# A change to a kernel

A Trainium2 kernel in Tile. Each change is traced through the code before it is run; then its result is given, and at the end why.

## The inputs

From the reference program:

~~~python
D_MODEL = 1024
BATCH = 1
SEQ = 256
DEPTH = 1
MLA_HEADS = 8
MLA_Q_RANK = 384
MLA_KV_RANK = 256
MLA_NOPE = 64
MLA_ROPE = 32
MLA_V = 64
ROPE_BASE = 10000.0
DIFF_HEADS = 4
DIFF_D = 64
IN_SPLITS = (MLA_Q_RANK, MLA_KV_RANK, MLA_ROPE,
             2 * DIFF_HEADS * DIFF_D, 2 * DIFF_HEADS * DIFF_D, DIFF_HEADS * 2 * DIFF_D)
IN_WIDTH = sum(IN_SPLITS)
IN_OFFSETS = tuple(int(v) for v in np.cumsum(IN_SPLITS)[:-1])
REL_BUCKETS = 32
REL_MAX_DIST = 128
MEM_LEN = 256
MEM_HEADS = 4
MEM_HEAD_DIM = D_MODEL // MEM_HEADS
D_FF = 2816
Q_BLOCK = 128
ALPHA = (2.0 * DEPTH) ** 0.25
BETA = (8.0 * DEPTH) ** -0.25
LN_EPS = 1e-5
RMS_EPS = 1e-6
DEPTH_2 = 2
HEAD_DIM = 64
N_HEADS = D_MODEL // HEAD_DIM
HEADS_A = (N_HEADS * 3) // 8
HEADS_B = N_HEADS // 4
HEADS_C = N_HEADS - HEADS_A - HEADS_B
D_A = HEADS_A * HEAD_DIM
D_B = HEADS_B * HEAD_DIM
D_C = HEADS_C * HEAD_DIM
D_MIX = D_A + D_B + D_C
D_PROJ = 2 * D_A + 2 * D_B + 3 * D_C
CONV_A_WIDTH = 31
CONV_C_WIDTH = 3
def setup_inputs(seed=0):
    out = dict(first_inputs(seed))
    for name, value in second_inputs(seed + 1).items():
        if name != "x":
            out[name + "_2"] = value
    for name, value in third_inputs(seed + 2).items():
        if name != "x":
            out[name + "_3"] = value
    return out
def setup_inputs(seed=0):
    import zlib
    import numpy as np
    out = dict(_drawn_inputs(seed))
    spreads = {}
    factors = {'q_norm_g': 8.0,
     'kv_norm_g': 8.0,
     'lam_q1': 3.017,
     'lam_k1': 4.56,
     'lam_q2': 2.973,
     'lam_k2': 4.108,
     'diff_norm_g': 3.338,
     'b_gate': 4.084,
     'norm1_g_3': 8.0,
     'q_norm_g_3': 8.0,
     'k_norm_g_3': 8.0,
     'conv_b_3': 8.0,
     'd_skip_3': 200.0,
     'ssd_norm_g_3': 8.0,
     'norm2_g_3': 8.0,
     'w_peer_q_3': 3.755,
     'peer_keys1_3': 3.769,
     'peer_keys2_3': 3.819,
     'peer_u_3': 4.098,
     'peer_v_3': 3.735}
    for name, (base, spread) in spreads.items():
        noise = np.random.default_rng([zlib.crc32(name.encode()), seed]).standard_normal(out[name].shape)
        drawn = base * np.exp(spread * noise) if base else spread * noise
        out[name] = __import__('jax').numpy.asarray(drawn.astype(out[name].dtype))
    for name, factor in factors.items():
        out[name] = (out[name] * factor).astype(out[name].dtype)
    return out
~~~

## The kernel

This version passes the check below. Parts that the changes do not touch are left out, as marked.

~~~python
import math
from contextlib import ExitStack
import numpy as np
import concourse.bass as bass
from concourse import mybir
F32 = mybir.dt.float32
F32R = mybir.dt.float32r
BF16 = mybir.dt.bfloat16
U32 = mybir.dt.uint32
AF = mybir.ActivationFunctionType
OP = mybir.AluOpType
AX = mybir.AxisListType
PSUM = bass.MemoryType.PSUM
# ... lines 14 to 24 stand in the diff
    def take(self, k=1):
        yield lambda: self.n >= k
        self.n -= k
    def put(self, k=1):
        self.n += k
class XT:
    def __init__(self, hi, lo, ready=False):
        self.p = hi, lo
        self.ev = [Event(), Event()]
        self.out = [Event(), Event()]
        if ready:
            for e in self.ev:
                e.t = 0.0
    def __getitem__(self, i):
        return self.p[i]
    def at(self, k, s=slice(None)):
        return self.p[0][:, k, s], self.p[1][:, k, s]
class LayerNorm:
    def __init__(self, K, xs, i, a, eps, T=True):
        self.K, self.xs, self.i, self.a, self.eps, self.T = K, xs, i, a, eps, T
        self.ys, self.xT = [], None
    def load(self):
        K = self.K
# ... lines 48 to 50 left out
        K, nc = self.K, self.K.nc
# ... lines 52 to 70 left out
class Gated:
    def __init__(self, K, ya):
        self.K, self.ya, self.xT = K, ya, None
    def load(self):
        pass
    def fin(self, t, acc):
        for n in range(2):
            y = self.ya[t][:, n * 512:n * 512 + 512]
            self.K.nc.vector.tensor_tensor(y, y, acc[n], op=OP.mult)
class LayerNormRms(LayerNorm):
    def __init__(self, K, xs, i, a, eps, row):
        super().__init__(K, xs, i, a, eps, False)
        self.row = row
# ... lines 84 to 91 left out
class RmsNorm:
    def __init__(self, K, xs, row, half=False, final=None, last=False, spill=None):
        self.K, self.xs, self.row, self.half, self.final, self.last, self.spill = K, xs, row, half, final, last, spill
    def load(self):
        K = self.K
# ... lines 97 to 99 left out
    def fin(self, t, acc):
        K, x = self.K, self.xs[t]
# ... lines 102 to 116 left out
        if self.spill is not None:
            K.nc.sync.dma_start(self.spill[ts(t)], x)
        K.rms_to_T(x, t, self.g, self.xT, lat)
class Kern:
# ... lines 121 to 128 stand in the diff
        if isinstance(w, (int, float)):
            return [self.now + w]
# ... lines 131 to 142 left out
    def spawn(self, gen, wait=None):
        self.tasks.append([self.cond(wait), gen])
# ... lines 145 to 160 left out
    def mm(self, out, a, b, start, stop):
        n = 1
        for s in b.shape[1:]:
            n *= s
        if b.dtype == F32:
            n = 4 * max(n, 256)
        elif b.dtype == F32R and n < 256:
            n *= 4
        self.now += max(n, 64) / 2.4
        self.nc.tensor.matmul(out, a, b, start=start, stop=stop)
    def tp(self, out, a, ident=None):
        self.now += 107
        self.nc.tensor.transpose(out, a, self.ident if ident is None else ident)
    def done(self, ev, lat):
        ev.t = self.now + lat
    def pool(self, ctx, name, bufs, **kw):
        return ctx.enter_context(self.tc.tile_pool(name=name, bufs=bufs, **kw))
    def open_base(self, ctx):
        self.const = self.pool(ctx, "const", 1)
        self.sm = self.pool(ctx, "sm", 2)
# ... lines 181 to 186 left out
        nc.gpsimd.affine_select(out=self.ident, in_=self.ident, compare_op=OP.not_equal, fill=1.0, base=0,
                                pattern=[[-1, 128]], channel_multiplier=1)
        self.c3 = 238
        self.nhalf = self.const.tile([128, 32], F32, name="nhalf")
        nc.vector.memset(self.nhalf, -0.5)
    def open_weights(self, ctx, raw=3, hi=4, lo=4):
        self.wr = self.pool(ctx, "wr", raw)
        self.wh = self.pool(ctx, "wh", hi)
        self.wl = self.pool(ctx, "wl", lo)
        self.base = self.wh, self.wl
        self.rings = [self.base]
    def more_weights(self, ctx, n, share=False):
        w = self.pool(ctx, "w2h", n), self.pool(ctx, "w2l", n)
        if share:
            self.rings = [self.base, w]
            ctx.callback(setattr, self, "rings", [self.base])
        return w
    def bank(self, shape):
        return self.ps.tile(shape, F32, name="w", tag="w")
    def t(self, shape, tag, pool=None, dt=F32, **kw):
# ... lines 207 to 212 stand in the diff
            self.rings = self.rings[1:] + [pool]
        wh, wl = pool
        eng = eng or self.one
        raw = self.wr.tile([128, 2048], F32, name="wraw", tag="wraw")
# ... lines 217 to 221 left out
            h = wh.tile([128, 1024], F32R, name="whi", tag="whi")
# ... lines 223 to 227 left out
        def get(k, c0=0, c1=cb):
            h, l = parts[k // kk]
# ... lines 230 to 235 stand in the diff
        self.mm(out, a[0], b[0], False, stop)
    def hl(self, src, hi, lo, eng=None):
        self.nc.scalar.activation(hi, src, AF.Copy)
        (eng or self.nc.vector).tensor_tensor(lo, src, hi.bitcast(F32), op=OP.subtract)
    def fm256(self, xT, w, kt=8, ncol=2):
# ... lines 241 to 246 left out
    def tm_w(self, name, nb, kt=8, kg=4, cb=512, lead=(), pool=None):
        return [self.W(self.A[name][lead + (g, nb)], kg, cb, pool) for g in range(kt // kg)]
    def tm_t(self, xT, ws, t, kt=8, cb=512):
        p = self.bank([128, 512])
        kg = kt // len(ws)
        for k in range(kt):
            self.mm3(p[:, :cb], xT.at(k, ts(t)), ws[k // kg](k % kg), k == 0, k == kt - 1)
        return p
# ... lines 255 to 257 left out
        src = self.A["rows"]
        self.nc.sync.dma_start(g, bass.AP(tensor=src.tensor, offset=src.offset + i * 1024, ap=[[0, 128], [1, n]]))
# ... lines 260 to 274 left out
    def new_xT(self, last=False):
# ... lines 276 to 279 left out
    def to_T(self, h, n, t, xT, k0=0):
# ... lines 281 to 305 left out
    def rms_to_T(self, x, t, g, xT, lat):
        rs = self.rms_rs(x)
        h = self.t([128, 1024], "hn", self.big)
        for j in range(2):
# ... lines 310 to 321 stand in the diff
        def weights(f, pool=None, eng=None):
            return [self.W(A[n][lead + (0, f)], 8, 256, pool, eng) for n in (n1, n3)]
# ... lines 324 to 331 left out
        def turn(h, t, hT):
            self.to_T(h, 2, t, hT)
# ... lines 334 to 340 stand in the diff
            for f in range(TM):
                if f == len(ws):
# ... lines 343 to 350 left out
        def up(f):
# ... lines 352 to 361 left out
            for e in h.ev:
# ... lines 363 to 381 stand in the diff
                    nxt.fin(t, acc[t])
# ... lines 383 to 393 left out
        sm = self.t([128, 16], "smx")
# ... lines 395 to 401 left out
    def scores4(self, t, nk, pool, mm, evac, halves=False):
# ... lines 403 to 419 left out
        for i, src in enumerate((P0[:, :128], P1[:, :128], P1[:, 128:256])):
# ... lines 421 to 427 left out
    def block1(self):
        nc, A = self.nc, self.A
        xT = self.new_xT()
        self.load_T(A["xT"], xT)
        xs = [self.t([128, 1024], f"x{t}", self.xp) for t in range(2)]
        def late():
            for t in range(2):
                nc.sync.dma_start(xs[t], A["x"][ts(t)])
            nc.sync.dma_start(self.cols, A["cols"])
# ... lines 437 to 454 stand in the diff
        self.nc.sync.dma_start(raw, src)
        r = raw.rearrange("p (k c) -> p k c", k=8)
        for j in range(2):
            s = (slice(None), slice(4 * j, 4 * j + 4))
# ... lines 459 to 477 stand in the diff
            gd = self.bcast(9, 128, "gd", m1)
# ... lines 479 to 485 stand in the diff
                sq = self.t([128, 1024], "sq", self.big, BF16, bufs=1)
                ms = self.t([128, 2], "ms2")
                nc.scalar.activation(sq[:, :384], ca[t][:, :384], AF.Square, scale=1.0, accum_out=ms[:, 0:1])
                nc.scalar.activation(sq[:, 384:640], ca[t][:, 384:640], AF.Square, accum_out=ms[:, 1:2])
                r1 = self.rstd(ms[:, 0:1], 1, 1.0 / 384, 1e-6)
                r2 = self.rstd(ms[:, 1:2], 1, 1.0 / 256, 1e-6, "rt")
                cn = ca[t]
                nc.vector.scalar_tensor_tensor(cn[:, :384], ca[t][:, :384], r1[:, :1], gq[:, :384],
                                               op0=OP.mult, op1=OP.mult)
                nc.vector.scalar_tensor_tensor(cn[:, 384:640], ca[t][:, 384:640], r2[:, :1], gq[:, 384:],
                                               op0=OP.mult, op1=OP.mult)
# ... lines 497 to 511 stand in the diff
                w = self.W(A["w_in_qk"][0, c], 8, 256)
                p = yield from self.fm256(xT, w)
                dst = (qd if c < 2 else kd)[:, 2 * (c % 2):2 * (c % 2) + 2]
                nc.scalar.activation(dst, p, AF.Copy)
            vd = [m1.tile([128, 512], F32, name=f"vd{t}") for t in range(2)]
            ws = self.tm_w("w_in_v", 0)
# ... lines 518 to 521 left out
            qT = m1.tile([96, 8, 256], F32, name="qT")
# ... lines 523 to 563 left out
            for j in range(2):
                w = self.W(A["w_kv_b"][0, j], 2, 512)
                for t in range(2):
                    p = self.bank([128, 4, 128])
                    pf = p.rearrange("p h d -> p (h d)")
# ... lines 569 to 573 left out
                    if j == 1:
                        self.spawn(turn(kt[t], kT, t), 1500)
# ... lines 576 to 581 stand in the diff
            def latent_attn(g):
                P = []
                for t in range(2):
                    nk = 128 * (t + 1)
                    mk = mask[:, 256 - nk:256]
                    def score(p, h):
                        self.mm(p, qT[:, 4 * g + h, ts(t)], kT[:, 4 * g + h, :nk], True, True)
# ... lines 589 to 608 left out
                def score(p, h):
                    b = slice(64 * (h % 2), 64 * (h % 2) + 64)
                    j = 2 * g + h // 2
                    self.mm(p, qd[b, j, ts(t)], kd[b, j, :nk], True, True)
# ... lines 613 to 673 left out
            for cb in range(2):
# ... lines 675 to 677 left out
                for i, w, src in ((1, wd, odT), (0, wm, oT)):
                    yield src.ev
                    for f in range(4):
                        for k in range(4):
                            self.mm3(ps[f][:, i], w(k, f * 128, f * 128 + 128), src.at(k), k == 0, k == 3)
                        if i == 0:
# ... lines 684 to 687 left out
                            nc.vector.tensor_tensor(a[:, 0], a[:, 0], a[:, 1], op=OP.add)
                            self.hl(a[:, 0], mixT[0][:, j], mixT[1][:, j])
# ... lines 690 to 696 stand in the diff
        q = []
# ... lines 698 to 705 left out
        Ssem.put(2)
        pv(2)
        yield
        pv(3)
# ... lines 710 to 720 stand in the diff
                    for kp, w in zip(grp, ws):
                        for b in range(2):
                            k = 2 * kp + b
                            self.mm3(acc[t][n], xT.at(k, ts(t)), w(b, n * 512, n * 512 + 512), k == 0, k == 7)
                        yield
                if grp[-1] == 3:
                    if t and nxt.xT:
# ... lines 728 to 752 stand in the diff
        large = 16 + (np.log(nf / np.float32(16)) / np.float32(math.log(8.0)) * np.float32(16)).astype(np.int32)
        bucket = np.where(n < 16, n, np.minimum(large, 31))
        for b in range(32):
            d = np.nonzero(bucket == b)[0]
# ... lines 757 to 771 stand in the diff
        qT = mp.tile([128, 8, 256], F32, name="mqT")
        kT = mp.tile([128, 8, 256], F32, name="mkT")
        for name, src, dst in (("mem_w_k", mT, kT), ("mem_w_q", xT, qT)):
# ... lines 775 to 780 left out
        oT = self.new_xT()
        P, ready = [None, None], [Event(), Event()]
        def attn(t):
            def score(p, h):
                for j in range(2):
                    self.mm(p, qT[:, 2 * h + j, ts(t)], kT[:, 2 * h + j], j == 0, j == 1)
# ... lines 787 to 822 left out
                out(h - 1)
# ... lines 824 to 838 stand in the diff
        nc, A = self.nc, self.A
        c0 = 16 + l * 111
        col = lambda i, j=None: self.cols[:, c0 + i:c0 + (i + 1 if j is None else j)]
        with ExitStack() as ctx:
            m = self.pool(ctx, "mx", 1)
            m2 = self.pool(ctx, "mx2", 2)
            wx = self.more_weights(ctx, 6, True)
            mixT = self.new_xT()
            eb, ec, ea = ([Event(), Event()] for _ in range(3))
            ws = m.tile([128, 4, 128], F32, name="ws")
# ... lines 849 to 854 left out
            def spatial(t, pb):
# ... lines 856 to 867 left out
                for h in range(4):
                    c = slice(h * 64, h * 64 + 64)
                    nc.vector.scalar_tensor_tensor(o[:, c], p[:, h], bs[:, h:h + 1], u[:, c], op0=OP.add, op1=OP.mult)
                yield 2500
# ... lines 872 to 881 stand in the diff
            left = Sem(0)
            ge = (nc.gpsimd,)
            def taps(j):
                for k in range(31):
                    wk = col(31 * j + k)
                    src = av[:, j, k:k + 256]
# ... lines 888 to 894 left out
            def norm_a(t):
# ... lines 896 to 907 left out
                for j in range(3):
                    nc.scalar.activation(y[:, j], p[:, j], AF.Silu, scale=col(96 + j), bias=col(99 + j))
# ... lines 910 to 916 stand in the diff
                hv = self.t([128, 256], "hv", m2)
                nc.scalar.activation(th, p[:, 1], AF.Tanh, scale=0.5)
                nc.scalar.activation(hv, p[:, 0], AF.Copy, scale=0.5)
                nc.vector.scalar_tensor_tensor(av[:, j, 30:], th, 1.0, hv, op0=OP.add, op1=OP.mult)
# ... lines 921 to 926 stand in the diff
                w = self.W(A["w_in_cx_2"][l, 0, j], 8, 256, eng=ge)
# ... lines 928 to 945 left out
            nxt.load()
# ... lines 947 to 952 stand in the diff
                            yield (ea if k < 3 else eb if k < 5 else ec)[t]
                            self.mm3(acc[t][n], mixT.at(k, ts(t)), w(0, n * 512, n * 512 + 512), k == 3, k == 2)
# ... lines 955 to 959 left out
    def block3(self, xs, xT):
        nc, A = self.nc, self.A
        xd = self.tc.dram_tile([256, 1024], F32, name="xres")
        with ExitStack() as ctx:
            p3 = self.pool(ctx, "p3", 1)
            ya = [p3.tile([128, 1024], F32, name=f"ya{t}") for t in range(2)]
# ... lines 966 to 974 stand in the diff
                    c = slice(n * 512, n * 512 + 512)
                    nc.vector.tensor_tensor(mixed[t][:, c], mixed[t][:, c], acc[t][n], op=OP.mult)
# ... lines 977 to 981 left out
    def gates3(self, name, xT, dst):
        nc = self.nc
        for n in range(2):
            c = slice(n * 512, n * 512 + 512)
            ws = self.tm_w(name, n)
# ... lines 987 to 991 left out
    def moba(self, xT, ctx, p3, ya):
# ... lines 993 to 999 stand in the diff
                       allow_small_or_imprecise_dtypes=True)
        nc.gpsimd.affine_select(out=dist, in_=dist, compare_op=OP.is_ge, fill=-NEG, base=128,
                                pattern=[[-1, 256]], channel_multiplier=1)
        oT = self.new_xT()
# ... lines 1004 to 1019 left out
        def attn(hf, g, qT, kT, v):
# ... lines 1021 to 1023 left out
                def score(p, h):
                    b = slice(64 * (h % 2), 64 * (h % 2) + 64)
                    j = 2 * g + h // 2
                    self.mm(p, qT[b, j, ts(t)], kT[b, j, :nk], True, True)
# ... lines 1028 to 1039 left out
            yield from self.causal_out(P, lambda h: (v[0][:, 4 * g + h], v[1][:, 4 * g + h]), oT, 4 * hf + 2 * g, S3, pv1)
            left.put()
# ... lines 1042 to 1048 stand in the diff
                    yield from X3.take()
                    p = self.tm_t(xT, ws[i], t)
# ... lines 1051 to 1068 left out
        nc, A = self.nc, self.A
# ... lines 1070 to 1072 left out
        sc = p3.tile([32, 3], F32, name="dtsc")
# ... lines 1074 to 1114 left out
        nc, A = self.nc, self.A
# ... lines 1116 to 1121 left out
        c3 = self.c3
# ... lines 1123 to 1131 left out
        acc = [[None, None], [None, None]]
        room, mroom, oroom, left = Sem(3), Sem(1), Sem(1), Sem(0)
# ... lines 1134 to 1245 left out
    def peer(self, xT, xd, out):
        nc, A = self.nc, self.A
        with ExitStack() as ctx:
            self.open_weights(ctx, 2, 3, 3)
            pk = self.pool(ctx, "pk", 1)
            i2T = pk.tile([128, 256], F32, name="i2T")
            i1T = pk.tile([128, 256], BF16, name="i1T")
            gws = pk.tile([128, 256, 3], BF16, name="gws")
            io = pk.tile([128, 128], BF16, name="io")
# ... lines 1255 to 1262 stand in the diff
                        for k in range(k0, k0 + 4):
                            self.mm3(ps[b], w(k, b * 128, b * 128 + 128), xT.at(k), k == 0, k == 7)
                    yield
                for b in range(2):
# ... lines 1267 to 1281 stand in the diff
                t0 = 4 * q
                B = self.t([128, 4, 128], "B", oh, BF16, bufs=3)
# ... lines 1284 to 1346 left out
            for t in range(2):
                for n in range(2):
# ... lines 1349 to 1374 stand in the diff
        nc.vector.max_index(idx[:, 0:8], val[:, 0:8], src)
# ... lines 1376 to 1439 stand in the diff
        with ExitStack() as ctx:
# ... lines 1441 to 1459 left out
def pack(W, kg, cb):
    K, N = W.shape
    return np.ascontiguousarray(W.reshape(K // (128 * kg), kg, 128, N // cb, cb).transpose(0, 3, 2, 1, 4)
                                ).reshape(K // (128 * kg), N // cb, 128, kg * cb)
def layout(i):
    i = {k: np.asarray(v) for k, v in i.items()}
    f = np.float32
    A = {}
# ... lines 1468 to 1471 left out
    for n in ("ffn1", "ffn2"):
        A[n + "_w1"] = pack(i[n + "_w1"][0], 8, 256)
# ... lines 1474 to 1480 stand in the diff
    A["w_kv_b"] = pack(i["w_kv_b"][0], 2, 512)
    A["w_gate"] = pack(i["w_gate"][0], 8, 256)
# ... lines 1483 to 1496 left out
    rows = np.zeros((32, 1024), f)
    put = [i["ln1_g"][0], i["ln1_b"][0], i["ln2_g"][0], i["ln2_b"][0], i["ln3_g"][0], i["ln3_b"][0],
           i["ln4_g"][0], i["ln4_b"][0], np.concatenate([i["q_norm_g"][0], i["kv_norm_g"][0]]), i["diff_norm_g"][0]]
# ... lines 1500 to 1545 left out
        A[n] = pack(i[n][0], 2, 1024)
    A["w_peer_q_3"] = pack(i["w_peer_q_3"][0], 8, 256)
    keys = np.stack([i["peer_keys1_3"][0], i["peer_keys2_3"][0]], 1)
# ... lines 1549 to 1560 left out
    A = {k: nc.dram_tensor("in_" + k, v.shape, mybir.dt.from_np(v.dtype), kind="ExternalInput").ap()
         for k, v in arrays.items()}
# ... lines 1563 to 1567 left out
~~~

## The check

Each version is built for the chip and then run in the instruction-level simulator with its race detector on. The run must end, and the outputs must be finite and agree with the reference within bounds. A version can fail by a data race, a semaphore race, a deadlock, NaN or inf, wrong values, a read of memory that it has not written, or a refusal by the build. The simulator fills memory that was never written with NaN and refuses most reads of bytes that still belong to an earlier tile. Tile gives a tile its slot at its first write; tiles of one tag take their slots in the order in which the code first writes them, while other ready work may be reordered; a deadlock over slots is found when the kernel is built. The race detector takes semaphore waits and drains, with what follows from them, as order. Queue order serves between TensorE's matmuls and transposes, except in the row-tile case below; on another engine it does not order a compute instruction's write after an earlier compute instruction's read, whatever the distance. It also counts as data races, when nothing orders them, two engines on one PSUM bank and 32-partition quadrant, reads included; two matmuls from different row tiles of one tiling mode into one bank and quadrant; and two Pool instructions in which different Q7 cores both read or both write the same 16 partitions, the cores being counted from each operand's start partition. A wait on an engine's compute instruction covers its earlier compute instructions. Most reads of SBUF or PSUM bytes last written under another tensor's name are refused, padding included.

## Change 1, to the kernel above

~~~diff
--- before.py
+++ after.py
@@ -14,11 +14,19 @@
 ALPHA = 2.0 ** 0.25
 NEG = -1.0e30
 L_LN, L_RMS, L_HL, L_GLU, L_SM, L_CP = 6000, 5000, 1500, 2200, 8000, 1200
-TAP, TOP = 500, 2300
+TAP, TOP = 500, 2400
 def ts(t):
     return slice(t * 128, t * 128 + 128)
 class Event:
     t = None
+class Pace:
+    def __init__(self, K, k):
+        self.K, self.k, self.at = K, k, 0.0
+    def __call__(self, us):
+        self.at = max(self.at, self.K.now - 3000) + us * self.k
+        e = Event()
+        e.t = self.at
+        return e
 class Sem:
     def __init__(self, n):
         self.n = n
@@ -121,8 +129,10 @@
     def __init__(self, tc, A):
         self.tc, self.nc, self.A = tc, tc.nc, A
         self.now, self.tasks = 0.0, []
+        self.made, self.coming = {}, []
         self.one = (self.nc.vector,)
         self.two = (self.nc.vector, self.nc.gpsimd)
+        self.mix = self.one
     def cond(self, w):
         if w is None:
             return []
@@ -207,6 +217,9 @@
         return (pool or self.sm).tile(shape, dt, name=tag, tag=tag, **kw)
     def W(self, src, kg, cb, pool=None, eng=None):
         nc = self.nc
+        key = src.tensor.name, src.offset
+        if key in self.made:
+            return self.made.pop(key)
         n = kg * cb
         if pool is None:
             pool = self.rings[0]
@@ -230,6 +243,10 @@
             o = (k % kk) * cb
             return h[:, o + c0:o + c1], l[:, o + c0:o + c1]
         return get
+    def ahead(self):
+        for src, kg, cb in self.coming:
+            self.made[src.tensor.name, src.offset] = self.W(src, kg, cb, self.base)
+        self.coming = []
     def mm3(self, out, a, b, start, stop):
         self.mm(out, a[1], b[0], start, False)
         self.mm(out, a[0], b[1], False, False)
@@ -310,12 +327,12 @@
             c = slice(j * 512, j * 512 + 512)
             self.nc.vector.scalar_tensor_tensor(h[:, c], x[:, c], rs, g[:, c], op0=OP.mult, op1=OP.mult)
         self.spawn(self.tchain(h, t, xT), lat)
-    def ffn(self, xT, n1, n3, n2, nxt, lead=(), swap=False):
+    def ffn(self, xT, n1, n3, n2, nxt, lead=()):
         with ExitStack() as ctx:
             self.hp = self.pool(ctx, "hp", 4)
             self.w2 = self.more_weights(ctx, 8)
-            yield from self.ffn_(xT, n1, n3, n2, nxt, lead, swap)
-    def ffn_(self, xT, n1, n3, n2, nxt, lead, swap):
+            yield from self.ffn_(xT, n1, n3, n2, nxt, lead)
+    def ffn_(self, xT, n1, n3, n2, nxt, lead):
         nc, A = self.nc, self.A
         NF, TM, TAIL = 11, 2, 3
         acc = [[None, None], [None, None]]
@@ -334,7 +351,7 @@
             self.done(hT.ev[t], L_HL)
             yield
         hs = [new_h() for _ in range(TM)]
-        pools = (self.w2 if swap else None), self.w2
+        pools = self.base, self.w2
         ws = [weights(0, pools[0])]
         for t in range(2):
             yield xT.ev[t]
@@ -363,19 +380,22 @@
                 self.done(e, L_GLU + L_HL)
             return h
         def down(fs):
-            ws = [self.W(A[n2][lead + (f, 0)], 2, 1024, self.w2) for f in fs]
+            ws = {f: self.W(A[n2][lead + (f, 0)], 2, 1024, self.w2) for f in fs}
             last = fs[-1] == NF - 1
+            if last:
+                self.ahead()
             for t in range(2):
                 for n in range(2):
                     if acc[t][n] is None:
                         acc[t][n] = self.bank([128, 512])
             for t in range(2):
-                for n in range(2):
-                    for w, f in zip(ws, fs):
-                        yield hs[f].ev[t]
-                        for b in range(2):
-                            self.mm3(acc[t][n], hs[f].at(b, ts(t)), w(b, n * 512, n * 512 + 512),
-                                     f == 0 and b == 0, f == NF - 1 and b == 1)
+                for part in (fs[:-1], fs[-1:]) if last and t == 0 else (fs,):
+                    for n in range(2):
+                        for f in part:
+                            yield hs[f].ev[t]
+                            for b in range(2):
+                                self.mm3(acc[t][n], hs[f].at(b, ts(t)), ws[f](b, n * 512, n * 512 + 512),
+                                         f == 0 and b == 0, f == NF - 1 and b == 1)
                 if last:
                     if t:
                         yield nxt.xT.out[0]
@@ -437,18 +457,27 @@
             yield
         self.spawn(late(), 20000)
         n = LayerNorm(self, xs, 0, 2.0 * ALPHA, 4e-5)
+        prep = {}
+        self.spawn(self.prepare(prep), 60000)
+        wa = A["w_in_a"]
+        self.coming = [(wa[0, 0][:, k * 336:k * 336 + m * 336], m, 336) for k, m in ((0, 3), (3, 3), (6, 2))]
         yield from self.ffn(xT, "ffn1_w1", "ffn1_w3", "ffn1_w2", n)
         n, n0 = LayerNorm(self, n.ys, 1, ALPHA, 1e-5), n
-        yield from self.mixer1(n0.xT, n)
+        mixT = yield from self.mixer1(n0.xT, prep)
+        self.coming = [(A["mem_w_k"][0, c], 8, 256) for c in range(2)]
+        yield from self.out_proj(mixT, "w_o", n)
         with ExitStack() as ctx:
             mp = self.pool(ctx, "memp", 1)
             self.sp = self.pool(ctx, "sp", 2)
             self.more_weights(ctx, 4, True)
             n, n0 = LayerNorm(self, n.ys, 2, ALPHA, 1e-5), n
-            yield from self.mem_attn(n0.xT, n, mp)
+            oT = yield from self.mem_attn(n0.xT, mp)
+        self.coming = [(A[k][0, 0], 8, 256) for k in ("ffn2_w1", "ffn2_w3")]
+        yield from self.out_proj(oT, "mem_w_o", n)
         n0 = n
         n = LayerNormRms(self, n0.ys, 3, 2.0 * ALPHA, 4e-5, 10)
-        yield from self.ffn(n0.xT, "ffn2_w1", "ffn2_w3", "ffn2_w2", n, swap=True)
+        self.coming = [(A[k][0, 0, 0], 8, 256) for k in ("ffn1_w_gate_2", "ffn1_w_up_2")]
+        yield from self.ffn(n0.xT, "ffn2_w1", "ffn2_w3", "ffn2_w2", n)
         return n.ys, n.xT
     def load_T(self, src, xT):
         raw = self.wr.tile([128, 2048], F32, name="wraw", tag="wraw")
@@ -459,19 +488,14 @@
             self.hl(r[s], xT[0][s], xT[1][s])
         for e in xT.ev:
             e.t = self.now
-    def mixer1(self, xT, nxt):
+    def mixer1(self, xT, prep):
         nc, A = self.nc, self.A
         mm = nc.tensor.matmul
         with ExitStack() as ctx:
             m1 = self.pool(ctx, "m1", 1)
-            self.sp = self.pool(ctx, "sp", 3)
             pA = ExitStack()
             a1 = self.pool(pA, "a1", 1)
-            mask = m1.tile([128, 256], F32, name="mask")
-            nc.gpsimd.memset(mask, 0.0)
-            nc.gpsimd.affine_select(out=mask, in_=mask, compare_op=OP.is_ge, fill=NEG, base=128,
-                                    pattern=[[-1, 256]], channel_multiplier=1)
-            bias = self.rel_bias(m1, a1)
+            wx = self.more_weights(pA, 3, True)
             rot = a1.tile([128, 2, 2, 32], F32, name="rot")
             nc.sync.dma_start(rot, A["rope"])
             gq = self.bcast(8, 640, "gq", a1)
@@ -479,7 +503,6 @@
             nc.vector.tensor_scalar(gd, gd, 0.8, None, op0=OP.mult)
             bg = m1.tile([128, 16], F32, name="bg")
             nc.vector.tensor_scalar(bg, self.cols[:, 0:16], 0.5, None, op0=OP.mult)
-            nlam = self.lam(m1, a1)
             ca = [a1.tile([128, 672], F32, name=f"ca{t}") for t in range(2)]
             cT = XT(a1.tile([128, 5, 256], F32R, name="cTh"), a1.tile([128, 5, 256], F32R, name="cTl"))
             def latent(t):
@@ -497,15 +520,19 @@
                 yield 5000
                 self.to_T(cn, 5, t, cT)
                 self.done(cT.ev[t], L_HL)
-            for j in range(2):
-                ws = self.tm_w("w_in_a", j, cb=336)
-                for t in range(2):
-                    yield xT.ev[t]
-                    p = self.tm_t(xT, ws, t, cb=336)
-                    nc.scalar.activation(ca[t][:, j * 336:(j + 1) * 336], p[:, :336], AF.Copy)
-                    if j == 1:
-                        self.spawn(latent(t))
+            ws = []
+            for t in range(2):
+                yield xT.ev[t]
+                for j in range(2):
+                    if t == 0:
+                        ws.append([self.W(A["w_in_a"][0, j][:, k * 336:(k + m) * 336], m, 336, self.base if 3 * j + k < 4 else wx)
+                                   for k, m in ((0, 3), (3, 3), (6, 2))])
+                    p = self.bank([128, 512])[:, :336]
+                    for k in range(8):
+                        self.mm3(p, xT.at(k, ts(t)), ws[j][k // 3](k % 3), k == 0, k == 7)
+                    nc.scalar.activation(ca[t][:, j * 336:(j + 1) * 336], p, AF.Copy)
                     yield
+                self.spawn(latent(t))
             qd = m1.tile([128, 4, 256], F32, name="qd")
             kd = m1.tile([128, 4, 256], F32, name="kd")
             for c in range(4):
@@ -576,6 +603,16 @@
             yield lambda: left.n == 4
             pA.close()
             b1 = self.pool(ctx, "b1", 1)
+            self.sp = self.pool(ctx, "sp", 3)
+            mask = b1.tile([128, 256], F32, name="mask")
+            nc.gpsimd.memset(mask, 0.0)
+            nc.gpsimd.affine_select(out=mask, in_=mask, compare_op=OP.is_ge, fill=NEG, base=128,
+                                    pattern=[[-1, 256]], channel_multiplier=1)
+            bias = b1.tile([128, 8, 256], F32, name="bias")
+            rows = prep["rows"]
+            nc.sync.dma_start(bias, bass.AP(tensor=rows.tensor, offset=rows.offset + 127,
+                                            ap=[[510, 128], [128 * 511, 8], [1, 256]]))
+            nlam = prep["nlam"]
             S3, pv1 = Sem(3), Sem(1)
             oT = XT(b1.tile([128, 4, 256], F32R, name="oTh"), b1.tile([128, 4, 256], F32R, name="oTl"))
             sc = 96 ** -0.5
@@ -690,7 +727,7 @@
                         yield
             for e in mixT.ev:
                 self.done(e, 2500)
-            yield from self.out_proj(mixT, "w_o", nxt)
+        return mixT
     def causal_out(self, P, v, oT, j, Ssem, lock):
         yield from lock.take()
         o = self.bank([128, 2, 256])
@@ -710,11 +747,17 @@
         lock.put()
         s = (slice(None), slice(j, j + 2))
         self.hl(o, oT[0][s], oT[1][s])
-    def out_proj(self, xT, name, nxt, lead=()):
+    def out_proj(self, xT, name, nxt, n=6):
+        with ExitStack() as ctx:
+            w2 = self.more_weights(ctx, n)
+            yield from self.out_proj_(xT, name, nxt, [self.base] + [w2 if n > 2 * i else self.base for i in range(3)])
+    def out_proj_(self, xT, name, nxt, pools):
         nxt.load()
         acc = [[self.bank([128, 512]) for _ in range(2)] for _ in range(2)]
         for grp in ([0], [1], [2, 3]):
-            ws = [self.W(self.A[name][lead + (kp, 0)], 2, 1024) for kp in grp]
+            ws = [self.W(self.A[name][kp, 0], 2, 1024, pools[kp]) for kp in grp]
+            if grp[-1] == 3:
+                self.ahead()
             for t in range(2):
                 yield xT.ev[t]
                 for n in range(2):
@@ -728,25 +771,24 @@
                         yield nxt.xT.out[0]
                     nxt.fin(t, acc[t])
                     yield
-    def lam(self, pool, tmp):
+    def prepare(self, prep):
         nc = self.nc
         src = self.A["lam"]
-        lp = self.t([128, 6, 64], "tmp", tmp)
+        lp = self.t([128, 1024], "hn", self.big)[:, :384].rearrange("p (i d) -> p i d", i=6)
         l, pr = lp[:, :4], lp[:, 4:]
         nc.sync.dma_start(l, bass.AP(tensor=src.tensor, offset=src.offset, ap=[[0, 128], [64, 4], [1, 64]]))
-        s = pool.tile([128, 4], F32, name="lams")
+        s = self.t([128, 4], "lams", self.const)
         nc.vector.tensor_tensor(pr, l[:, 0:4:2], l[:, 1:4:2], op=OP.mult)
         nc.vector.tensor_reduce(s[:, :2], pr, axis=AX.X, op=OP.add)
         nc.scalar.activation(s[:, 2:4], s[:, 0:2], AF.Exp)
-        r = pool.tile([128, 1], F32, name="nlam")
+        r = self.t([128, 1], "nlam", self.const)
         nc.vector.tensor_tensor(r, s[:, 3:4], s[:, 2:3], op=OP.subtract)
         nc.vector.tensor_scalar(r, r, -(0.8 - 0.6 * math.exp(0.0)), None, op0=OP.add)
-        return r
-    def rel_bias(self, pool, tmp):
-        nc = self.nc
-        rb = tmp.tile([8, 32], F32, name="rb")
+        prep["nlam"] = r
+        yield 5000
+        hn = self.t([128, 1024], "hn", self.big)
+        rb, row = hn[:8, 512:544], hn[:8, :512]
         nc.sync.dma_start(rb, self.A["rel_biasT"])
-        row = self.t([8, 512], "tmp", tmp)
         nc.gpsimd.memset(row, NEG)
         n = np.arange(256)
         nf = np.maximum(n, 1).astype(np.float32)
@@ -757,15 +799,14 @@
             if len(d):
                 d0, d1 = int(d[0]), int(d[-1])
                 nc.vector.tensor_copy(row[:, 255 - d1:256 - d0], rb[:, b:b + 1].to_broadcast([8, d1 - d0 + 1]))
+            if b % 8 == 7:
+                yield 5000
         scr = self.tc.dram_tile([8, 512], F32, name="rbscr")
-        rep = self.tc.dram_tile([8, 128, 511], F32, name="rbrep")
+        rows = self.tc.dram_tile([8, 128, 511], F32, name="rbrep")
         nc.sync.dma_start(scr, row)
-        nc.sync.dma_start(rep, bass.AP(tensor=scr.tensor, offset=scr.offset, ap=[[512, 8], [0, 128], [1, 511]]))
-        o = pool.tile([128, 8, 256], F32, name="bias")
-        nc.sync.dma_start(o, bass.AP(tensor=rep.tensor, offset=rep.offset + 127,
-                                     ap=[[510, 128], [128 * 511, 8], [1, 256]]))
-        return o
-    def mem_attn(self, xT, nxt, mp):
+        nc.sync.dma_start(rows, bass.AP(tensor=scr.tensor, offset=scr.offset, ap=[[512, 8], [0, 128], [1, 511]]))
+        prep["rows"] = rows
+    def mem_attn(self, xT, mp):
         nc, A = self.nc, self.A
         mT = XT(mp.tile([128, 8, 256], F32R, name="mTh"), mp.tile([128, 8, 256], F32R, name="mTl"))
         self.load_T(A["memT"], mT)
@@ -824,15 +865,21 @@
         out(3)
         for e in oT.ev:
             self.done(e, L_HL)
-        yield from self.out_proj(oT, "mem_w_o", nxt)
+        return oT
     def block2(self, xs, xT):
         for l in range(2):
             n = RmsNorm(self, xs, 11 + 4 * l, True)
+            self.coming = [(self.A["w_in_b_2"][l, g, 0], 4, 512) for g in range(2)]
             yield from self.ffn(xT, "ffn1_w_gate_2", "ffn1_w_up_2", "ffn1_w_down_2", n, (l,))
             n, n0 = RmsNorm(self, xs, 12 + 4 * l), n
+            self.coming = [(self.A[k][l, 0, 0], 8, 256) for k in ("ffn2_w_gate_2", "ffn2_w_up_2")]
             yield from self.mixer2(n0.xT, l, n)
             n, n0 = RmsNorm(self, xs, 14, True) if l == 0 else RmsNorm(self, xs, 21, True, 18), n
-            yield from self.ffn(n0.xT, "ffn2_w_gate_2", "ffn2_w_up_2", "ffn2_w_down_2", n, (l,), True)
+            if l == 0:
+                self.coming = [(self.A[k][1, 0, 0], 8, 256) for k in ("ffn1_w_gate_2", "ffn1_w_up_2")]
+            else:
+                self.coming = [(self.A["w_in_q_3"][g, 0], 4, 512) for g in range(2)]
+            yield from self.ffn(n0.xT, "ffn2_w_gate_2", "ffn2_w_up_2", "ffn2_w_down_2", n, (l,))
             xT = n.xT
         return xs, xT
     def mixer2(self, xT, l, nxt):
@@ -872,10 +919,9 @@
                 self.to_T(o, 2, t, mixT, 3)
                 self.done(eb[t], L_HL)
             wb = self.tm_w("w_in_b_2", 0, lead=(l,))
-            for t in range(2):
-                yield xT.ev[t]
-                self.spawn(spatial(t, self.tm_t(xT, wb, t)))
-                yield
+            yield xT.ev[0]
+            self.spawn(spatial(0, self.tm_t(xT, wb, 0)))
+            yield
             av = m.tile([128, 3, 30 + 256], F32, name="av")
             nc.gpsimd.memset(av[:, :, :30], 0.0)
             cv = m.tile([128, 3, 256], F32, name="cv")
@@ -910,7 +956,7 @@
                 self.hl(y, mixT[0][:, 0:3, ts(t)], mixT[1][:, 0:3, ts(t)])
                 self.done(ea[t], 3000)
             for j in range(3):
-                w = self.W(A["w_in_a_2"][l, 0, j], 8, 256)
+                w = self.W(A["w_in_a_2"][l, 0, j], 8, 256, wx)
                 yield xT.ev
                 p = yield from self.fm256(xT, w)
                 th = self.t([128, 256], "th", m2)
@@ -921,6 +967,8 @@
                 self.spawn(taps(j))
             for t in range(2):
                 self.spawn(norm_a(t), lambda: left.n == 3)
+            self.spawn(spatial(1, self.tm_t(xT, wb, 1)))
+            yield
             cc = m.tile([128, 3, 2 + 256], F32, name="cc")
             nc.gpsimd.memset(cc[:, :, :2], 0.0)
             for j in range(3):
@@ -947,6 +995,8 @@
             acc = [[self.bank([128, 512]) for _ in range(2)] for _ in range(2)]
             for grp, pool in (((3, 4), self.base), ((5, 6), self.base), ((7, 0, 1, 2), wx)):
                 ws = [self.W(A["w_out_2"][l, k, 0], 1, 1024, pool, ge) for k in grp]
+                if pool is wx:
+                    self.ahead()
                 for t in range(2):
                     for n in range(2):
                         for k, w in zip(grp, ws):
@@ -966,9 +1016,10 @@
             with ExitStack() as c2:
                 self.sp = self.pool(c2, "sp", 3)
                 oT, dt = yield from self.moba(xT, c2, p3, ya)
-                yield from self.out_proj(oT, "w_attn_o_3", Gated(self, ya))
+            yield from self.out_proj(oT, "w_attn_o_3", Gated(self, ya), 2)
             mixed = [self.t([128, 1024], "hn", self.big) for _ in range(2)]
-            acc = yield from self.ssd(xT, ctx, dt, mixed)
+            with ExitStack() as c2:
+                acc = yield from self.ssd(xT, c2, dt, mixed)
             mixT = self.new_xT()
             for t in range(2):
                 for n in range(2):
@@ -993,7 +1044,7 @@
         nc, A = self.nc, self.A
         a1 = self.pool(ctx, "ma", 1)
         a2 = self.pool(ctx, "mb", 2)
-        self.more_weights(ctx, 4, True)
+        wx = self.more_weights(ctx, 4, True)
         S3, X3, pv1, left = Sem(3), Sem(3), Sem(1), Sem(0)
         dist = a1.tile([128, 256], F32, name="dist")
         nc.gpsimd.iota(dist, pattern=[[-1, 256]], base=128, channel_multiplier=1,
@@ -1042,7 +1093,7 @@
         for hf in range(2):
             dst = [self.t([128, 4, 256], n + "T", a2) for n in "qk"]
             evs = [Event() for _ in range(4)]
-            ws = [self.tm_w("w_in_q_3", hf), self.tm_w("w_in_k_3", hf)]
+            ws = [self.tm_w("w_in_q_3", hf, pool=self.base), self.tm_w("w_in_k_3", hf, pool=wx)]
             for t in range(2):
                 yield xT.ev[t]
                 for i in range(2):
@@ -1255,8 +1306,8 @@
             nc.gpsimd.iota(io, pattern=[[1, 128]], base=0, channel_multiplier=0, allow_small_or_imprecise_dtypes=True)
             oh = self.pool(ctx, "oh", 2)
             actA = pk.tile([128, 64, 256], F32, name="actA")
-            def u_pair(c, dst):
-                w = self.W(A["peer_uT"][0, c], 8, 256)
+            def u_pair(c, dst, eng=None):
+                w = self.W(A["peer_uT"][0, c], 8, 256, eng=eng)
                 ps = [self.bank([128, 256]) for _ in range(2)]
                 for k0 in (0, 4):
                     for b in range(2):
@@ -1267,15 +1318,11 @@
                     nc.scalar.activation(dst[:, (2 * c + b) % 64], ps[b], AF.Gelu)
             with ExitStack() as c2:
                 tk = self.pool(c2, "tk", 1)
+                self.more_weights(c2, 3, True)
                 left = Sem(0)
-                with ExitStack() as c3:
-                    s = yield from self.scores_peer(xT, tk, self.pool(c3, "tq", 1))
-                tk = self.pool(c2, "tk2", 1)
-                self.more_weights(c2, 3, True)
-                for t in range(2):
-                    self.spawn(self.topk(t, s, tk, i1T, i2T, gws, left))
+                yield from self.scores_peer(xT, tk, i1T, i2T, gws, left)
                 for c in range(32):
-                    yield from u_pair(c, actA)
+                    yield from u_pair(c, actA, self.mix)
                 yield lambda: left.n == 2
             actB = self.pool(ctx, "actB", 1).tile([128, 64, 256], F32, name="actB")
             def onehot(q, half):
@@ -1349,26 +1396,28 @@
                     c = slice(n * 512, n * 512 + 512)
                     nc.vector.tensor_tensor(x[:, t, c], x[:, t, c], acc[t][n], op=OP.add)
                     nc.sync.dma_start(out[ts(t), c], x[:, t, c])
-    def scores_peer(self, xT, tk, tq):
+    def scores_peer(self, xT, tk, i1T, i2T, gws, left):
         nc, A = self.nc, self.A
-        keys = tq.tile([128, 16, 128], F32, name="keys")
-        nc.sync.dma_start(keys, A["keysT"])
-        qT = tq.tile([128, 16, 256], F32, name="pq")
-        for c in range(8):
-            w = self.W(A["w_peer_q_3"][0, c], 8, 256)
+        s, room = [], Sem(5)
+        self.spawn(self.topk(s, room, tk, i1T, i2T, gws, left))
+        def score(h, q, keys):
+            p = self.bank([128, 2, 2, 128])
+            for t in range(2):
+                for i in range(2):
+                    self.mm(p[:, t, i], q[:, i, ts(t)], keys[:, i], True, True)
+            s.append(self.t([128, 2, 2, 128], "psc", tk, bufs=5))
+            nc.scalar.activation(s[h], p, AF.Copy)
+            yield
+        for h in range(8):
+            w = self.W(A["w_peer_q_3"][0, h], 8, 256)
             yield xT.ev
             p = yield from self.fm256(xT, w)
-            nc.scalar.activation(qT[:, 2 * c:2 * c + 2], p, AF.Copy)
-        s = []
-        for t in range(2):
-            s.append(tk.tile([128, 16, 128], F32, name=f"sc{t}"))
-            for j in range(0, 16, 4):
-                p = self.bank([128, 4, 128])
-                for i in range(4):
-                    self.mm(p[:, i], qT[:, j + i, ts(t)], keys[:, j + i], True, True)
-                nc.scalar.activation(s[t][:, j:j + 4], p, AF.Copy)
-                yield
-        return s
+            q = self.t([128, 2, 256], "pq", tk, bufs=3)
+            nc.scalar.activation(q, p, AF.Copy)
+            keys = self.t([128, 2, 128], "keys", tk, bufs=3)
+            nc.sync.dma_start(keys, A["keysT"][:, 2 * h:2 * h + 2])
+            yield from room.take()
+            self.spawn(score(h, q, keys), 2500)
     def top16(self, src, val, idx, tmp):
         nc = self.nc
         nc.vector.max(val[:, 0:8], src)
@@ -1376,64 +1425,70 @@
         nc.vector.match_replace(out=tmp, in_to_replace=val[:, 0:8], in_values=src, imm_value=-3.0e38)
         nc.vector.max(val[:, 8:16], tmp)
         nc.vector.max_index(idx[:, 8:16], val[:, 8:16], tmp)
-    def topk(self, t, s, tk, i1T, i2T, gws, left):
+    def topk(self, s, room, tk, i1T, i2T, gws, left):
         nc = self.nc
-        io16 = tk.tile([128, 16], F32, name=f"io16{t}")
+        pace = Pace(self, TOP)
+        io16 = tk.tile([128, 16], F32, name="io16")
         nc.gpsimd.iota(io16, pattern=[[1, 16]], base=0, channel_multiplier=0, allow_small_or_imprecise_dtypes=True)
-        if t:
-            yield lambda: left.n == 1
-        v = self.t([128, 16, 16], "kv", tk)
-        ix = self.t([128, 16, 16], "kix", tk, U32)
-        tmp = self.t([128, 256], "ktmp", tk)
-        for j in range(16):
-            self.top16(s[t][:, j], v[:, j], ix[:, j], tmp[:, :128])
-            if j % 2:
-                yield TOP
-        ixf = self.t([128, 16, 16], "kixf", tk)
-        nc.vector.tensor_copy(ixf, ix)
-        cand = self.t([128, 8, 16, 16], "cand", tk)
-        nc.vector.tensor_tensor(cand, v[:, 0:16:2, :, None].to_broadcast([128, 8, 16, 16]),
-                                v[:, 1:16:2, None, :].to_broadcast([128, 8, 16, 16]), op=OP.add)
-        sv = self.t([128, 8, 16], "sv", tk)
-        pos = self.t([128, 8, 16], "pos", tk, U32)
+        two = lambda shape, tag, dt=F32: [self.t(shape, f"{tag}{t}", tk, dt) for t in range(2)]
+        v, sv = two([128, 16, 16], "kv"), two([128, 8, 16], "sv")
+        ix, pos = two([128, 16, 16], "kix", U32), two([128, 8, 16], "pos", U32)
         for h in range(8):
-            self.top16(cand[:, h].rearrange("p a b -> p (a b)"), sv[:, h], pos[:, h], tmp)
-            yield TOP
-        g = self.t([128, 3, 8, 16], "kg", tk)
-        sv0 = sv
-        sv = self.t([128, 8, 16], "se", tk)
-        nc.vector.tensor_tensor(sv, sv0, sv0[:, :, 0:1].to_broadcast([128, 8, 16]), op=OP.subtract)
-        nc.scalar.activation(sv, sv, AF.Exp)
-        sm = self.t([128, 8], "ksm", tk)
-        nc.vector.tensor_reduce(sm, sv, axis=AX.X, op=OP.add)
-        nc.vector.reciprocal(sm, sm)
-        nc.vector.tensor_tensor(g[:, 2], sv, sm[:, :, None].to_broadcast([128, 8, 16]), op=OP.mult)
-        for half, sh in ((0, OP.logical_shift_right), (1, OP.bitwise_and)):
-            pi = self.t([128, 8, 16], "pi", tk, U32)
-            nc.vector.tensor_scalar(pi, pos, 4 if half == 0 else 15, None, op0=sh)
-            pf = self.t([128, 8, 16], "pf", tk)
-            nc.vector.tensor_copy(pf, pi)
-            for h in range(8):
-                o = self.t([128, 16, 16], "koh", tk)
-                nc.vector.tensor_tensor(o, pf[:, h, :, None].to_broadcast([128, 16, 16]),
-                                        io16[:, None, :].to_broadcast([128, 16, 16]), op=OP.is_equal)
-                nc.vector.tensor_tensor(o, o, ixf[:, 2 * h + half, None, :].to_broadcast([128, 16, 16]), op=OP.mult)
-                nc.vector.tensor_reduce(g[:, half, h], o, axis=AX.X, op=OP.add)
-                if h % 2:
-                    yield TOP
-        yield 4000
-        p = self.bank([128, 3, 128])
-        for j in range(3):
-            self.tp(p[:, j], g[:, j].rearrange("p h k -> p (h k)"))
-        nc.vector.tensor_copy(i1T[:, ts(t)], p[:, 0])
-        nc.vector.tensor_copy(i2T[:, ts(t)], p[:, 1])
-        r = self.t([128, 128], "kr", tk)
-        nc.vector.tensor_copy(r, p[:, 2])
-        for j in range(3):
-            nc.vector.tensor_copy(gws[:, ts(t), j], r)
-            if j < 2:
-                nc.vector.tensor_tensor(r, r, gws[:, ts(t), j], op=OP.subtract)
-        left.put()
+            yield lambda: len(s) > h
+            yield 600
+            for t in range(2):
+                for i in range(2):
+                    tmp = self.t([128, 256], "ktmp", tk, bufs=2)
+                    self.top16(s[h][:, t, i], v[t][:, 2 * h + i], ix[t][:, 2 * h + i], tmp[:, :128])
+                    yield pace(1.0)
+                cand = self.t([128, 16, 16], "cand", tk, bufs=2)
+                nc.vector.tensor_tensor(cand, v[t][:, 2 * h, :, None].to_broadcast([128, 16, 16]),
+                                        v[t][:, 2 * h + 1, None, :].to_broadcast([128, 16, 16]), op=OP.add)
+                tmp = self.t([128, 256], "ktmp", tk, bufs=2)
+                self.top16(cand.rearrange("p a b -> p (a b)"), sv[t][:, h], pos[t][:, h], tmp)
+                yield pace(2.0)
+            room.put()
+        es = two([128, 8, 16], "se")
+        for e, x in zip(es, sv):
+            nc.vector.tensor_tensor(e, x, x[:, :, 0:1].to_broadcast([128, 8, 16]), op=OP.subtract)
+        for e in es:
+            nc.scalar.activation(e, e, AF.Exp)
+        for t in range(2):
+            ixf = self.t([128, 16, 16], "kixf", tk)
+            nc.vector.tensor_copy(ixf, ix[t])
+            g = self.t([128, 3, 8, 16], "kg", tk)
+            e = es[t]
+            sm = self.t([128, 8], "ksm", tk)
+            nc.vector.tensor_reduce(sm, e, axis=AX.X, op=OP.add)
+            nc.vector.reciprocal(sm, sm)
+            nc.vector.tensor_tensor(g[:, 2], e, sm[:, :, None].to_broadcast([128, 8, 16]), op=OP.mult)
+            yield pace(1.0)
+            for half, sh in ((0, OP.logical_shift_right), (1, OP.bitwise_and)):
+                pi = self.t([128, 8, 16], "pi", tk, U32)
+                nc.vector.tensor_scalar(pi, pos[t], 4 if half == 0 else 15, None, op0=sh)
+                pf = self.t([128, 8, 16], "pf", tk)
+                nc.vector.tensor_copy(pf, pi)
+                for h in range(8):
+                    o = self.t([128, 16, 16], "koh", tk, bufs=3)
+                    nc.vector.tensor_tensor(o, pf[:, h, :, None].to_broadcast([128, 16, 16]),
+                                            io16[:, None, :].to_broadcast([128, 16, 16]), op=OP.is_equal)
+                    nc.gpsimd.tensor_tensor(o, o, ixf[:, 2 * h + half, None, :].to_broadcast([128, 16, 16]), op=OP.mult)
+                    nc.vector.tensor_reduce(g[:, half, h], o, axis=AX.X, op=OP.add)
+                    if h % 2:
+                        yield pace(1.6)
+            yield 3000
+            p = self.bank([128, 3, 128])
+            for j in range(3):
+                self.tp(p[:, j], g[:, j].rearrange("p h k -> p (h k)"))
+            nc.vector.tensor_copy(i1T[:, ts(t)], p[:, 0])
+            nc.vector.tensor_copy(i2T[:, ts(t)], p[:, 1])
+            r = self.t([128, 128], "kr", tk)
+            nc.vector.tensor_copy(r, p[:, 2])
+            for j in range(3):
+                nc.vector.tensor_copy(gws[:, ts(t), j], r)
+                if j < 2:
+                    nc.vector.tensor_tensor(r, r, gws[:, ts(t), j], op=OP.subtract)
+            left.put()
 def build(tc, A, out, upto=4):
     K = Kern(tc, A)
     def main():
@@ -1474,7 +1529,7 @@
         A[n + "_w3"] = pack(i[n + "_w3"][0], 8, 256)
         A[n + "_w2"] = pack(i[n + "_w2"][0], 2, 1024)
     w = i["w_in"][0]
-    A["w_in_a"] = pack(w[:, :672], 4, 336)
+    A["w_in_a"] = pack(w[:, :672], 8, 336)
     A["w_in_qk"] = pack(w[:, 672:1696], 8, 256)
     A["w_in_v"] = pack(w[:, 1696:], 4, 512)
     A["w_q_b"] = pack(i["w_q_b"][0], 3, 384)
~~~

### Trace

1. The hunks in order.
- TOP 2400, a `Pace` class, `self.made`, `self.coming`, `self.mix`.
- `W` returns a ready weight keyed by tensor name and offset; `ahead` builds weights in `self.base`.
- `ffn` loses `swap`; `pools = self.base, self.w2`. `down` keys `ws` by f and splits the last group at t = 0.
- `block1` spawns `prepare` and moves the `out_proj` calls out of the mixer pools.
- `mixer1`: `w_in_a` repacked to (8, 336), t outside j, `wx` of 3; `sp`, `mask`, `bias` move behind `pA.close()`.
- `out_proj` opens its own `w2`; `lam` and `rel_bias` merge into `prepare`.
- `mixer2`: `spatial(1)` later, a-weights in `wx`.
- Block 3: `ssd` in `c2`, q weights in base, k weights in `wx`.
- Peer: per-head scores, `topk` over both t, one multiply on Pool.

2. Keys. Is each early weight fetched under the same key and shape? `w_in_a` is now [1, 2, 128, 2688]. `coming` slices [0,0] at columns 0, 1008 and 2016 with m = 3, 3, 2; `mixer1` slices j = 0 at k*336 for k = 0, 3, 6: the same offsets. For `w_in_b_2`, `tm_w` indexes lead + (g, nb) = [l, g, 0], as `coming` does. `weights` indexes lead + (0, f), giving [l, 0, 0] or [0, 0]; `mem_w_k` is [0, c]; `w_in_q_3` is [g, 0], hf = 0. Each matches, and `pop` prevents reuse.

3. The new K order. Contraction chunk k sits in piece k//3 at k%3: k = 0 is piece 0 row 0, k = 4 is piece 1 row 1, k = 7 is piece 2 row 1. The pack with kg = 8 puts chunk k at columns k*336. A piece has 1008 columns, under the 1024 of a `whi` tile. Start at k == 0 and stop at k == 7 stand on one bank. The arithmetic is the old one.

4. Slots in `mixer1`. The three early pieces hold 3 of 4 base slots until t = 1. For j = 1, 3*j+k is 3, 6, 9: one more in base (4 of 4) and two in `wx` (2 of 3). Nothing needs a slot whose reader is emitted later. The first `w_in_qk` weight then draws two slots from base, whose readers at t = 1 have been emitted. `w_in_v` takes two from each ring.

5. `ahead` in `ffn`. Before the last `down`, base holds at most the up weights of f = 10. `hs[f]` must exist before its use, so up(10) has been emitted, and its matmuls precede the new base writes. The next `ffn` pops f = 0 from base (4 slots), then f = 1 goes to `w2`. The last `down` has at most 3 entries by TAIL, 6 of 8 slots.

6. The split at t = 0. Parts are `fs[:-1]`, then `fs[-1:]`; for each n the f order in acc[0][n] stays ascending. The start flag is only at f = 0 and stop at f = 10, b = 1. The two n have separate banks, so no `first_mm` clears another group's bits.

7. `out_proj`. With n = 6, kp 0 is in base and kp 1, 2, 3 in `w2`: 3 × 2 = 6 slots. `ahead` then wants 4 base slots while kp 0 held 2; the readers of kp 0 for both t come in grp [0], already emitted. With n = 2, kp 1 is in `w2`, kp 2 and 3 in base, 4 slots, after kp 0 has been read; `coming` is empty there.
   Do `mixT` and `oT` survive the closed pools? They come from `new_xT()`, which takes no pool of the mixer; its body is left out.

8. `mixer2`. `wb` now stays through the three a-weights, 4 base slots. These weights go to `wx`: 3 × 2 = 6 of 6. `tm_t(xT, wb, 1)` is emitted before the `cx` weights draw on the rings, and `yield xT.ev` covers half 1. At the end base holds (5, 6), whose readers precede `ahead`, since `pool is wx` only in the third group.

9. Moba. Early q weights hold 4 base slots. q pops them and k takes `wx`, 4 of 4. Whether lines 1004 to 1019 draw a ring weight before the loop is not printed; no printed line does.

10. `prepare`. Are `prep["rows"]` and `prep["nlam"]` set before `mixer1` reads them? It starts at 60 µs and yields 5 µs five times. The first `ffn` gives 96 matmuls of 107 ns for each f, about 10 µs, times 11, plus the downs: over 150 µs. Both exist. The rows are memset over all 512 columns before the copies; `rb` lies in columns 512 to 543 of the same tile, disjoint. The `hn` tiles fall inside the `ffn`, before `fin` needs that tag. The bias read is offset 127 with steps 510 and 1, the former pattern. `nlam` lives in `const`.

11. Pool nesting in `mixer1`: m1, a1, w2h, w2l; `pA.close()` removes the last three, then b1 and `sp` open. `mask` and `bias` are written in b1 before `latent_attn`. Space in phase A gains 24 KiB for `wx` but loses 9 KiB of mask and bias and all of `sp`. The total cannot be formed.

12. Peer scores. q is [128, 2, 256], keys [128, 2, 128] from 2h; the bank [128, 2, 2, 128] is 2 KiB. The four matmuls are single-shot in disjoint columns, so cleared bits harm nothing. `psc` has 5 slots and `room` starts at 5: head 5 is spawned only after head 0's `room.put()`, behind every read of s[0]. When h = 5 blocks at `room.take()`, its q and keys use third slots at most, since scores 0 to 4 run independently. Appends follow spawn order at equal 2500 ns, so s[h] is right for h = 0, 3 and 7.

13. `topk`. v[t][:, 2h+i] matches the old j = 2h + i; `cand` adds row 2h against row 2h+1 as before. `ktmp` and `cand` are written and read in order. `lambda: len(s) > h` is tested while h is unchanged. `left.put()` stands inside the t loop, twice, meeting `left.n == 2`. `kg` and `kixf` have one slot; t = 0's transposes and Pool reads are emitted before t = 1's writes.

14. The Pool multiply takes `koh` and `ixf`, both fp32 SBUF from partition 0; the Trainium skill's PSUM page bars only PSUM operands for GpSimd. Core k stays on its own 16 partitions. Vector writes `o`, Pool rewrites it, Vector reduces it: edges on one tile that the framework tracks. Three slots only rotate.

15. `ssd` in `c2`: the returned acc are PSUM banks and `mixed` comes from `big`, both outside `c2`. `dt` comes out of `moba`, whose `p3` outlives `c2`; its allocation line is not printed. The `u_pair` argument `self.mix` is the vector tuple.

16. Weighing. No printed line gives a fault. The riskiest new access is an early weight in base held across a phase boundary; the `self.base if 3 * j + k < 4 else wx` line and the explicit `wx` pools close it. What remains is a slot cycle through an unprinted ring draw, or space. The forecast is a pass.

Verdict before the run: it passes the check (chance of passing: 77 in 100).

### Result

The version passed the check.

## Why change 1 passed

A near version deadlocked:

~~~text
DeadlockException: Deadlock detected!
Tile whi_16802 (needed by I-16804, InstActivation from kernel.py::238) is waiting for a slot of tag 'whi' (without tag= or offset=, a tile's tag is its name) of pool 'wh' (bufs=4); all of that tag's slots are held by whi_16615, whi_16619, whi_16625, whi_16629.
Tile wraw_17135 (needed by I-17136, InstDMACopy from kernel.py::230) is waiting for a slot of tag 'wraw' (without tag= or offset=, a tile's tag is its name) of pool 'wr' (bufs=3); all of that tag's slots are held by wraw_16800, wraw_17001, wraw_17065.
If the tiles on a line above must be live at the same time, raise bufs= for their tag or give some of them another tag.
[cut]
~~~

From that version to this one:

~~~diff
--- before.py
+++ after.py
@@ -1045,5 +1045,5 @@
         a1 = self.pool(ctx, "ma", 1)
         a2 = self.pool(ctx, "mb", 2)
-        self.more_weights(ctx, 4, True)
+        wx = self.more_weights(ctx, 4, True)
         S3, X3, pv1, left = Sem(3), Sem(3), Sem(1), Sem(0)
         dist = a1.tile([128, 256], F32, name="dist")
@@ -1094,5 +1094,5 @@
             dst = [self.t([128, 4, 256], n + "T", a2) for n in "qk"]
             evs = [Event() for _ in range(4)]
-            ws = [self.tm_w("w_in_q_3", hf), self.tm_w("w_in_k_3", hf)]
+            ws = [self.tm_w("w_in_q_3", hf, pool=self.base), self.tm_w("w_in_k_3", hf, pool=wx)]
             for t in range(2):
                 yield xT.ev[t]
~~~

The easiest place to break is `moba` at hf = 0. The two `w_in_q_3` weights were built early by `ahead` in `self.base`. Each is 4 × 512 = 2048 columns, two `whi` tiles of 1024, so together they hold 4 of 4 slots of `wh`.

The near version fetched k with `self.tm_w("w_in_k_3", hf)`. The q fetches return from `self.made` before `self.rings` is rotated, so the first k weight drew on `self.rings[0]`, the base. It needed a slot of q. The q slots are released only after the t = 1 `tm_t` on q, which follows the t = 0 `tm_t` on k on TensorE, and that one needs the k weight: a cycle.

The message fits. `whi_16802` waits for `wh` (bufs=4), held by `whi_16615`, `whi_16619`, `whi_16625`, `whi_16629`, likely the four q tiles. The `wraw_17135` line is likely the staging pool backed up behind it.

In this version `wx = self.more_weights(ctx, 4, True)` and `pool=wx` put k in its own 4 slots. `pool=self.base` keeps q in base at hf = 1. The deciding rule, that a tile waits while all of its tag's slots are held, comes from the message; which reads hold them, and their order, come from the code.

The trace in hindsight. The forecast was right. Step 9 decided it: q holds 4 base slots and k takes `wx`, 4 of 4. Step 16 names the same risk and the explicit `wx` pools, though not the cycle through the t = 1 read of q. Recounted: 96 matmuls of 107 ns are 10.2 µs for each f, 113 µs for 11, and the downs add about 56 µs; `prepare` yields five times.

Step 5 on where f = 1 goes, step 7 on `new_xT()`, step 9 on draws before the loop, step 11 on space and step 15 on `dt` rested on left-out lines. The pass settles that none of these stopped the build or spoiled the checked run; a chip run is not run.

To carry over. When weights are built ahead into a fixed pool, count its slots at the phase that consumes them. Check that every weight fetched before their last read in TensorE order finds free slots in that pool or draws on another pool.
